# A change to a kernel

A Trainium2 kernel in Tile. Each change is traced through the code before it is run; then its result is given, and at the end why.

## The inputs

From the reference program:

~~~python
D_MODEL = 2048
BATCH = 1
SEQ = 256
DEPTH = 2
PLE_DIM = 256
POOL_EXPAND = 2
E_POOL = POOL_EXPAND * D_MODEL
POOL_WINDOWS = (2, 4, 8, 16)
N_POOL_GROUPS = len(POOL_WINDOWS)
G_POOL = E_POOL // N_POOL_GROUPS
N_HEADS = D_MODEL // 128
Q_RANK = 512
KV_RANK = 512
NOPE_DIM = 128
ROPE_DIM = 64
V_DIM = 128
QK_DIM = NOPE_DIM + ROPE_DIM
E_MLA = N_HEADS * V_DIM
ROPE_THETA = 10000.0
Q_BLOCK = 128
SM_SCALE = QK_DIM ** -0.5
NEG_INF = -1e30
EPS = 1e-6
N_POOL_LAYERS = (DEPTH + 1) // 2
N_MLA_LAYERS = DEPTH // 2
MLA_IN_DIM = Q_RANK + KV_RANK + ROPE_DIM + E_MLA
kernel_name = "hybrid_pool_mla_sandwich_ple"
_drawn_inputs = setup_inputs
def setup_inputs(seed: int = 0) -> dict:
    key = jax.random.key(seed)
    ks = jax.random.split(key, 24)
    f32 = jnp.float32
    def nrm(k, shape, fan_in):
        return jax.random.normal(k, shape, f32) * (fan_in ** -0.5)
    def gain(k, shape):
        return 1.0 + 0.02 * jax.random.normal(k, shape, f32)
    offs = jax.random.randint(ks[2], (BATCH, 1), 0, 1024, dtype=jnp.int32)
    positions = offs + jnp.arange(SEQ, dtype=jnp.int32)[None, :]
    return {
        "x": jax.random.normal(ks[0], (BATCH, SEQ, D_MODEL), f32),
        "p": jax.random.normal(ks[1], (DEPTH, BATCH, SEQ, PLE_DIM), f32),
        "positions": positions,
        "pre_norm": gain(ks[3], (DEPTH, D_MODEL)),
        "post_norm": gain(ks[4], (DEPTH, D_MODEL)),
        "pool_w_in": nrm(ks[5], (N_POOL_LAYERS, D_MODEL, 2 * E_POOL), D_MODEL),
        "pool_w_group": nrm(ks[6], (N_POOL_LAYERS, N_POOL_GROUPS, G_POOL, G_POOL), G_POOL),
        "pool_scale": gain(ks[7], (N_POOL_LAYERS, E_POOL)),
        "pool_w_out": nrm(ks[8], (N_POOL_LAYERS, E_POOL, D_MODEL), E_POOL),
        "mla_w_in": nrm(ks[9], (N_MLA_LAYERS, D_MODEL, MLA_IN_DIM), D_MODEL),
        "mla_q_norm": gain(ks[10], (N_MLA_LAYERS, Q_RANK)),
        "mla_w_uq": nrm(ks[11], (N_MLA_LAYERS, Q_RANK, N_HEADS * QK_DIM), Q_RANK),
        "mla_kv_norm": gain(ks[12], (N_MLA_LAYERS, KV_RANK)),
        "mla_w_ukv": nrm(ks[13], (N_MLA_LAYERS, KV_RANK, N_HEADS * (NOPE_DIM + V_DIM)), KV_RANK),
        "mla_w_out": nrm(ks[14], (N_MLA_LAYERS, E_MLA, D_MODEL), E_MLA),
        "ple_norm": gain(ks[15], (DEPTH, D_MODEL)),
        "ple_w_gate": nrm(ks[16], (DEPTH, D_MODEL, D_MODEL), D_MODEL),
        "ple_w_proj": nrm(ks[17], (DEPTH, PLE_DIM, D_MODEL), PLE_DIM),
    }
def setup_inputs(seed=0):
    import zlib
    import numpy as np
    out = dict(_drawn_inputs(seed))
    spreads = {}
    factors = {'post_norm': 2.795,
     'pool_scale': 3.28,
     'mla_q_norm': 5.408,
     'mla_kv_norm': 4.137,
     'ple_norm': 22.946}
    for name, (base, spread) in spreads.items():
        noise = np.random.default_rng([zlib.crc32(name.encode()), seed]).standard_normal(out[name].shape)
        drawn = base * np.exp(spread * noise) if base else spread * noise
        out[name] = __import__('jax').numpy.asarray(drawn.astype(out[name].dtype))
    for name, factor in factors.items():
        out[name] = (out[name] * factor).astype(out[name].dtype)
    return out
~~~

## The kernel

This version passes the check below.

~~~python
from contextlib import ExitStack
import numpy as np
import concourse.bass as bass
import concourse.tile as tile
from concourse import mybir
from concourse._compat import with_exitstack
F32 = mybir.dt.float32
F32R = mybir.dt.float32r
I32 = mybir.dt.int32
AF = mybir.ActivationFunctionType
ALU = mybir.AluOpType
AX = mybir.AxisListType
P = 128
D = 2048
T = 256
KD = D // P
E = 4096
GW = 1024
WINDOWS = (2, 4, 8, 16)
PLE = 256
H = 16
RQ = 512
RKV = 512
ROPE = 64
NOPE = 128
VD = 128
SM_SCALE = float((NOPE + ROPE) ** -0.5)
NEG = -1e30
EPS = 1e-6
THETA = 10000.0
PAD = 16
CH = 8
SLOTS = 56
N_TILES = 3248
KO_POOL = 4
KO_GATE = 5
KO_LAT = 5
KO_OUT = 5
TWO_PI = 6.283185307179586
C1 = 6.28125
C2 = 0.0019350051879882812
C3 = TWO_PI - C1 - C2
MAGIC = 12582912.0
V_PRE = (0, 80)
V_POST = (16, 96)
V_PLE = (32, 112)
V_SCALE = 48
V_Q = 128
V_KV = 132
NV = 136
K_INV = 0
K_SGN = 1
K_EDGE = (2, 3, 6, 13)
K_ID = 28
K_MASK = K_ID + P
NK = K_MASK + P
def _matrices(inp):
    mi = inp["mla_w_in"][0]
    kpe = mi[:, RQ + RKV : RQ + RKV + ROPE]
    uq = inp["mla_w_uq"][0].reshape(RQ, H, NOPE + ROPE)
    ukv = inp["mla_w_ukv"][0].reshape(RKV, H, NOPE + VD)
    w = {
        "pool_in": inp["pool_w_in"][0],
        "lat": mi[:, : RQ + RKV],
        "kpe": np.concatenate([kpe, kpe], 1),
        "mla_g": mi[:, RQ + RKV + ROPE :],
        "q_pe": uq[:, :, NOPE:].reshape(RQ, H * ROPE),
        "q_no": uq[:, :, :NOPE].reshape(RQ, H * NOPE),
        "k_no": ukv[:, :, :NOPE].reshape(RKV, H * NOPE),
        "v": ukv[:, :, NOPE:].reshape(RKV, H * VD),
        "out0": inp["pool_w_out"][0],
        "out1": inp["mla_w_out"][0],
    }
    for g in range(4):
        w[f"mix{g}"] = inp["pool_w_group"][0, g]
    for layer in range(2):
        w[f"proj{layer}"] = inp["ple_w_proj"][layer]
        w[f"gate{layer}"] = inp["ple_w_gate"][layer]
    return w
def _pack(inp, order):
    w = _matrices(inp)
    out = np.empty((N_TILES // CH, P, CH * P), np.float32)
    for i, (name, k, m) in enumerate(order):
        c, j = divmod(i, CH)
        out[c, :, j * P : (j + 1) * P] = w[name][k * P : (k + 1) * P, m * P : (m + 1) * P]
    return out
def _consts():
    c = np.zeros((P, NK), np.float32)
    inv = (THETA ** (-np.arange(0, ROPE, 2, dtype=np.float64) / ROPE)).astype(np.float32)
    c[:, K_INV] = np.tile(inv, 4)
    c[:, K_SGN] = np.tile(np.repeat(np.float32([-1.0, 1.0]), 32), 2)
    for w, at in zip(WINDOWS, K_EDGE):
        c[:, at : at + w - 1] = (w / np.arange(1, w, dtype=np.float64)).astype(np.float32)
    c[:, K_ID : K_ID + P] = np.eye(P, dtype=np.float32)
    q, k = np.arange(P)[:, None], np.arange(P)[None, :]
    c[:, K_MASK : K_MASK + P] = np.where(k <= q, 0.0, NEG).astype(np.float32)
    return c
@with_exitstack
def tile_trunk(ctx: ExitStack, tc: tile.TileContext, ws, xp, pp, pos, vec, cst, outT):
    nc = tc.nc
    n_chunks = ws.shape[0]
    one = ctx.enter_context(tc.tile_pool(name="one", bufs=1))
    wp = ctx.enter_context(tc.tile_pool(name="wp", bufs=1))
    ap = ctx.enter_context(tc.tile_pool(name="ap", bufs=1))
    psp = ctx.enter_context(tc.tile_pool(name="psp", bufs=8, space=bass.MemoryType.PSUM))
    uid = [0]
    def nm(s):
        uid[0] += 1
        return f"{s}_{uid[0]}"
    def matmul(*a, **k):
        tc.keep_in_program_order(nc.tensor.matmul(*a, **k))
    def transpose(*a):
        tc.keep_in_program_order(nc.tensor.transpose(*a))
    def act_tile(dt=F32R):
        return ap.tile([P, 2 * T], dt, tag="act", name=nm("act"), bufs=SLOTS)
    halves = {}
    def f_tile(kind):
        t = halves.pop(kind, None)
        if t is not None:
            return t[:, T:]
        t = halves[kind] = act_tile(F32)
        return t[:, :T]
    def own_tile(tag, bufs):
        return ap.tile([P, T], F32, tag=tag, name=nm(tag), bufs=bufs)
    def tmp_tile():
        return own_tile("tmp", 6)
    def ps_tile():
        return psp.tile([P, 2 * T], F32, tag="ps", name=nm("ps"))
    class Weights:
        AHEAD_LOAD = 4
        AHEAD_SPLIT = 3
        def __init__(self):
            self.order = []
            self.raw, self.hl = {}, {}
            self.loaded = self.cut_to = 0
        def load(self):
            c = self.loaded
            self.loaded += 1
            t = self.raw[c] = wp.tile([P, CH * P], F32, tag="raw", name=nm("raw"), bufs=5)
            n = 2 if c < 2 else 1
            s = CH * P // n
            for i in range(n):
                nc.sync.dma_start(t[:, i * s : (i + 1) * s], ws[c][:, i * s : (i + 1) * s])
        def cut(self):
            c = self.cut_to
            self.cut_to += 1
            t = self.raw.pop(c)
            hl = self.hl[c] = wp.tile([P, 2, CH * P], F32R, tag="hl", name=nm("hl"), bufs=6)
            n = 2 if c < 2 else 1
            s = CH * P // n
            for i in range(n):
                r = slice(i * s, (i + 1) * s)
                nc.scalar.copy(hl[:, 0, r], t[:, r])
                nc.vector.tensor_tensor(hl[:, 1, r], t[:, r], hl[:, 0, r].bitcast(F32), ALU.subtract)
        def take(self, *tiles):
            c, j = divmod(len(self.order), CH)
            n = len(tiles)
            assert j + n <= CH
            self.order += tiles
            if j == 0:
                self.hl.pop(c - 1, None)
                while self.loaded < min(n_chunks, c + self.AHEAD_LOAD + 1):
                    self.load()
                ahead = min(self.AHEAD_SPLIT, c)
                while self.cut_to < min(n_chunks, c + ahead + 1):
                    self.cut()
            r = slice(j * P, (j + n) * P)
            return self.hl[c][:, 0, r], self.hl[c][:, 1, r]
    W = Weights()
    vs = one.tile([P, NV], F32, name="vs")
    cs = one.tile([P, NK], F32, name="cs")
    ident = cs[:, K_ID : K_ID + P]
    ones = one.tile([P, P], F32, name="ones")
    nc.gpsimd.memset(ones, 1.0)
    mean_d = one.tile([P, 1], F32, name="mean_d")
    nc.gpsimd.memset(mean_d, 1.0 / D)
    mean_r = one.tile([P, 1], F32, name="mean_r")
    nc.gpsimd.memset(mean_r, 1.0 / RQ)
    def col(i):
        return vs[:, i : i + 1]
    def split(src, gain=None):
        t = act_tile()
        if gain is None:
            nc.scalar.copy(t[:, :T], src)
            nc.vector.tensor_tensor(t[:, T:], src, t[:, :T].bitcast(F32), ALU.subtract)
        else:
            nc.scalar.activation(t[:, :T], src, AF.Copy, scale=gain)
            nc.vector.scalar_tensor_tensor(
                t[:, T:], src, gain, t[:, :T].bitcast(F32), ALU.mult, ALU.subtract
            )
        return t
    def mm(ps, x, w, first, last):
        hi, lo = W.take(w)
        matmul(ps, hi, x, start=first, stop=False)
        matmul(ps[:, :T], lo, x[:, :T], start=False, stop=last)
    def linear(xs, name, m):
        ps = ps_tile()
        n = len(xs)
        for k, x in enumerate(xs):
            mm(ps, x, (name, k, m), k == 0, k == n - 1)
        return ps
    def linear_short(xs, name, m):
        ps = ps_tile()[:, :T]
        n = len(xs)
        for k, x in enumerate(xs):
            hi, lo = W.take((name, k, m))
            matmul(ps, hi, x[:, :T], start=k == 0, stop=False)
            matmul(ps, hi, x[:, T:], start=False, stop=False)
            matmul(ps, lo, x[:, :T], start=False, stop=k == n - 1)
        return ps
    def outer_step(pss, x, name, k, n):
        for m, ps in enumerate(pss):
            mm(ps, x, (name, k, m), k == 0, k == n - 1)
    def whole(ps, out):
        t = tmp_tile()
        nc.scalar.copy(t, ps[:, T:])
        nc.vector.tensor_tensor(out, ps[:, :T], t, ALU.add)
        return out
    def add_square(acc, t, first):
        if first:
            nc.scalar.activation(acc, t, AF.Square)
        else:
            s = tmp_tile()
            nc.scalar.activation(s, t, AF.Square)
            nc.vector.tensor_tensor(acc, acc, s, ALU.add)
    def small(dt=F32):
        return ap.tile([P, 2], dt, tag="small", name=nm("small"), bufs=8)
    def rstd_steps(accs, mean):
        ps = ps_tile()
        for b in range(2):
            for i, acc in enumerate(accs):
                matmul(
                    ps[:, b : b + 1], acc[:, b * P : (b + 1) * P], mean,
                    start=i == 0, stop=i == len(accs) - 1,
                )
        m = small()
        nc.vector.tensor_scalar(m, ps[:, 0:2], EPS, None, ALU.add)
        y = small(I32)
        nc.vector.tensor_scalar(y, m.bitcast(I32), -0.5, 1597463007.0, ALU.mult, ALU.add)
        y = y.bitcast(F32)
        for _ in range(3):
            t, u, z = small(), small(), small()
            nc.vector.tensor_tensor(t, y, y, ALU.mult)
            nc.vector.scalar_tensor_tensor(u, t, -0.5, m, ALU.mult, ALU.mult)
            nc.vector.scalar_tensor_tensor(z, u, 1.5, y, ALU.add, ALU.mult)
            y = z
        dg = own_tile("dg", 2)
        for b in range(2):
            nc.vector.tensor_scalar(dg[:, b * P : (b + 1) * P], ident, y[:, b : b + 1], None, ALU.mult)
        yield None
        ps = ps_tile()[:, :T]
        matmul(ps, ones, dg, start=True, stop=True)
        r = own_tile("rstd", 3)
        nc.scalar.copy(r, ps)
        yield r
    nc.sync.dma_start(vs, vec)
    x_t = []
    for j in range(KD // 2):
        t = act_tile(F32)
        x_t += [t[:, :T], t[:, T:]]
        if j == 0:
            nc.sync.dma_start(t[:, :T], xp[:, 0, :])
            W.load()
            nc.sync.dma_start(t[:, T:], xp[:, 1, :])
        else:
            nc.sync.dma_start(t, xp[:, 2 * j : 2 * j + 2, :])
        if j % 2 == 1:
            W.load()
    nc.scalar.dma_start(cs, cst)
    u_buf = [one.tile([P, PAD + T], F32, name=f"u{i}") for i in range(4)]
    for t in u_buf:
        nc.gpsimd.memset(t[:, :PAD], 0.0)
    n_u = [0]
    def pooled(ps, rs, g):
        w = WINDOWS[g]
        u = u_buf[n_u[0] % len(u_buf)]
        n_u[0] += 1
        t = whole(ps, tmp_tile())
        nc.vector.tensor_tensor(u[:, PAD:], t, rs, ALU.mult)
        s, n = u, PAD + T
        step = 1
        while step < w:
            z = ap.tile([P, PAD + T], F32, tag="win", name=nm("win"), bufs=3)
            lo = 2 * step - 1
            nc.vector.tensor_tensor(z[:, lo:], s[:, lo:], s[:, lo - step : n - step], ALU.add)
            s = z
            step *= 2
        e = K_EDGE[g]
        nc.vector.tensor_tensor(
            s[:, PAD : PAD + w - 1], s[:, PAD : PAD + w - 1], cs[:, e : e + w - 1], ALU.mult
        )
        d = tmp_tile()
        nc.vector.scalar_tensor_tensor(d, s[:, PAD:], 1.0 / w, u[:, PAD:], ALU.mult, ALU.subtract)
        return split(d)
    def silu_gate(ps, rs):
        t = whole(ps, tmp_tile())
        nc.vector.tensor_tensor(t, t, rs, ALU.mult)
        s = f_tile("sg")
        nc.scalar.activation(s, t, AF.Silu)
        return s
    xs, pss = [], [ps_tile() for _ in range(KO_POOL)]
    for k in range(KD):
        xs.append(split(x_t[k], col(V_PRE[0] + k)))
        outer_step(pss, xs[k], "pool_in", k, KD)
    acc = own_tile("acc", 2)
    for k in range(KD):
        add_square(acc, x_t[k], k == 0)
    rs = None
    gated = []
    for g in range(4):
        pl = []
        if g == 0:
            pss.append(linear(xs, "pool_in", KO_POOL))
            st = rstd_steps([acc], mean_d)
            next(st)
            pss.append(linear(xs, "pool_in", KO_POOL + 1))
            rs = next(st)
            for ps in pss:
                pl.append(pooled(ps, rs, g))
        while len(pl) < 8:
            pl.append(pooled(linear(xs, "pool_in", 8 * g + len(pl)), rs, g))
        sg = [silu_gate(linear(xs, "pool_in", 32 + 8 * g + i), rs) for i in range(8)]
        for i in range(8):
            ps = linear(pl, f"mix{g}", i)
            t = whole(ps, tmp_tile())
            nc.vector.scalar_tensor_tensor(t, t, col(V_SCALE + 8 * g + i), sg[i], ALU.mult, ALU.mult)
            gated.append(split(t))
    def load_p(layer):
        t = act_tile(F32)
        nc.sync.dma_start(t, pp[layer])
        return [split(t[:, :T]), split(t[:, T:])]
    def load_h():
        h = []
        for j in range(KD // 2):
            t = act_tile(F32)
            nc.sync.dma_start(t, xp[:, 2 * j : 2 * j + 2, :])
            h += [t[:, :T], t[:, T:]]
        return h
    pi = one.tile([P, T], I32, name="pi")
    nc.gpsimd.dma_start(pi, pos.partition_broadcast(P))
    cosT = one.tile([P, T], F32, name="cosT")
    sinT = one.tile([P, T], F32, name="sinT")
    def angles():
        a, n, nh, r = (tmp_tile() for _ in range(4))
        nc.vector.tensor_copy(a, pi)
        nc.vector.tensor_scalar(a, a, cs[:, K_INV : K_INV + 1], None, ALU.mult)
        nc.vector.tensor_scalar(n, a, 1.0 / TWO_PI, MAGIC, ALU.mult, ALU.add)
        nc.vector.tensor_scalar(n, n, -MAGIC, None, ALU.add)
        nc.vector.tensor_scalar(nh, n, MAGIC * 4096.0, None, ALU.add)
        nc.vector.tensor_scalar(nh, nh, -MAGIC * 4096.0, None, ALU.add)
        nc.vector.tensor_tensor(n, n, nh, ALU.subtract)
        for c in (C1, C2, C3):
            for q in (nh, n):
                nc.vector.scalar_tensor_tensor(a, q, -c, a, ALU.mult, ALU.add)
        pi_f = float(np.nextafter(np.float32(np.pi), np.float32(0)))
        nc.vector.tensor_scalar(a, a, pi_f, -pi_f, ALU.min, ALU.max)
        nc.scalar.activation(sinT, a, AF.Sin, scale=cs[:, K_SGN : K_SGN + 1])
        nc.vector.tensor_scalar(r, a, -1.0, None, ALU.mult)
        nc.vector.tensor_tensor(r, r, a, ALU.max)
        nc.vector.tensor_scalar(r, r, -1.0, TWO_PI / 4, ALU.mult, ALU.add)
        nc.scalar.activation(cosT, r, AF.Sin)
    def mixer_end(layer, src, h, pss):
        name = f"out{layer}"
        o, acc, sq = [], own_tile("acc", 2), None
        for m in range(KD):
            if m == 4:
                ps_ = load_p(layer)
            if m == 6 and h is None:
                h = load_h()
            if m == 8 and layer == 0:
                angles()
            t = f_tile("o")
            o.append(t)
            if m == KD - 1:
                ps = linear_short(src, name, m)
                sq = tmp_tile()
                nc.scalar.activation(sq, ps, AF.Square)
                nc.vector.tensor_copy(t, ps)
                continue
            whole(pss[m] if m < len(pss) else linear(src, name, m), t)
            add_square(acc, t, m == 0)
        proj = []
        def proj_tiles(n):
            for _ in range(n):
                t = f_tile("proj")
                nc.scalar.copy(t, linear_short(ps_, f"proj{layer}", len(proj)))
                proj.append(t)
        proj_tiles(2)
        st = rstd_steps([acc, sq], mean_d)
        next(st)
        proj_tiles(6)
        rs = next(st)
        proj_tiles(4)
        acc2 = own_tile("acc", 2)
        xs, pss = [], [ps_tile() for _ in range(KO_GATE)]
        for k in range(KD):
            t = tmp_tile()
            nc.vector.scalar_tensor_tensor(t, o[k], col(V_POST[layer] + k), rs, ALU.mult, ALU.mult)
            nc.vector.tensor_tensor(h[k], h[k], t, ALU.add)
            xs.append(split(h[k], col(V_PLE[layer] + k)))
            outer_step(pss, xs[k], f"gate{layer}", k, KD)
            if len(proj) < KD:
                proj_tiles(1)
        for k in range(KD):
            add_square(acc2, h[k], k == 0)
        st = rstd_steps([acc2], mean_d)
        acc3 = own_tile("acc", 2) if layer == 0 else None
        nxt = []
        pss.append(linear(xs, f"gate{layer}", KO_GATE))
        next(st)
        pss.append(linear(xs, f"gate{layer}", KO_GATE + 1))
        rs2 = next(st)
        for m in range(KD):
            last = m == KD - 1
            z = tmp_tile()
            if last:
                nc.vector.tensor_tensor(z, linear_short(xs, f"gate{layer}", m), rs2, ALU.mult)
            else:
                ps = pss[m] if m < len(pss) else linear(xs, f"gate{layer}", m)
                whole(ps, z)
                nc.vector.tensor_tensor(z, z, rs2, ALU.mult)
            nc.scalar.activation(z, z, AF.Sigmoid)
            nc.vector.tensor_tensor(z, proj[m], z, ALU.mult)
            nc.vector.tensor_tensor(h[m], h[m], z, ALU.add)
            if layer == 0:
                nxt.append(split(h[m], col(V_PRE[1] + m)))
                add_square(acc3, h[m], m == 0)
            else:
                nc.sync.dma_start(outT[m], h[m])
        return h, nxt, acc3
    h, xs, acc = mixer_end(0, gated, None, [])
    def rope(x, out):
        sw = tmp_tile()
        for b in range(4):
            s = b ^ 1
            nc.scalar.copy(sw[32 * b : 32 * b + 32, :], x[32 * s : 32 * s + 32, :])
        t = tmp_tile()
        nc.vector.tensor_tensor(t, x, cosT, ALU.mult)
        nc.vector.tensor_tensor(sw, sw, sinT, ALU.mult)
        nc.vector.tensor_tensor(out, t, sw, ALU.add)
        return out
    pss = [ps_tile() for _ in range(KO_LAT)]
    for k in range(KD):
        outer_step(pss, xs[k], "lat", k, KD)
    st = rstd_steps([acc], mean_d)
    pss.append(linear(xs, "lat", KO_LAT))
    next(st)
    pss.append(linear(xs, "lat", KO_LAT + 1))
    rs = next(st)
    lat, accs = [], [own_tile("acc", 2), own_tile("acc", 2)]
    def latent(m):
        ps = pss[m] if m < len(pss) else linear(xs, "lat", m)
        t = whole(ps, tmp_tile())
        z = f_tile("lat")
        nc.vector.tensor_tensor(z, t, rs, ALU.mult)
        add_square(accs[m // 4], z, m % 4 == 0)
        lat.append(z)
    for m in range(8):
        latent(m)
    def normed(i, r, gain):
        out = []
        for m in range(4):
            z = lat[4 * i + m]
            nc.vector.tensor_tensor(z, z, r, ALU.mult)
            out.append(split(z, col(gain + m)))
        return out
    t = whole(linear(xs, "kpe", 0), tmp_tile())
    kraw = f_tile("k")
    nc.vector.tensor_tensor(kraw, t, rs, ALU.mult)
    kro = f_tile("k")
    rope(kraw, kro)
    kpe = []
    for b in range(2):
        t = f_tile("kpe")
        o = P // 2 * (1 - b)
        nc.gpsimd.memset(t[o : o + P // 2, :], 0.0)
        i = P // 2 * b
        nc.scalar.copy(t[i : i + P // 2, :], kro[i : i + P // 2, :])
        kpe.append(t)
    sg = []
    def gates(n):
        for _ in range(n):
            sg.append(silu_gate(linear(xs, "mla_g", len(sg)), rs))
    gates(3)
    st = [rstd_steps([a], mean_r) for a in accs]
    next(st[0])
    next(st[1])
    gates(1)
    ql = normed(0, next(st[0]), V_Q)
    kvl = normed(1, next(st[1]), V_KV)
    gates(2)
    qr = []
    for m in range(8):
        t = whole(linear(ql, "q_pe", m), tmp_tile())
        qr.append(rope(t, f_tile("qr")))
    gates(H - len(sg))
    maskr = one.tile([P, P], F32R, name="maskr")
    nc.scalar.copy(maskr, cs[:, K_MASK : K_MASK + P])
    identr = one.tile([P, P], F32R, name="identr")
    nc.scalar.copy(identr, ident)
    v = {}
    BLOCKS = ((0, P), (P, 2 * P))
    def values(g):
        pss = [ps_tile(), ps_tile()]
        for k in range(4):
            hi, lo = W.take(*[("v", k, 4 * g + i) for i in range(4)])
            for b, ps in enumerate(pss):
                xh = kvl[k][:, b * P : (b + 1) * P]
                xl = kvl[k][:, T + b * P : T + (b + 1) * P]
                matmul(ps, xh, hi, start=k == 0, stop=False)
                matmul(ps, xl, hi, start=False, stop=False)
                matmul(ps, xh, lo, start=False, stop=k == 3)
        for b, ps in enumerate(pss):
            t = v[g, b] = act_tile(F32)
            nc.scalar.copy(t, ps)
    def scores(h, qn, kn):
        ps = ps_tile()
        for b, (o, n) in enumerate(BLOCKS):
            q = slice(b * P, (b + 1) * P)
            d = ps[:, o : o + n]
            matmul(d, qn[:, q], kn[:, :n], start=True, stop=False)
            matmul(d, qr[h // 2][:, q], kpe[h % 2][:, :n], start=False, stop=False)
            matmul(ps[:, o + n - P : o + n], identr, maskr, start=False, stop=True)
        mx = ap.tile([P, 2], F32, tag="mx", name=nm("mx"), bufs=4)
        sm = ap.tile([P, 2], F32, tag="mx", name=nm("mx"), bufs=4)
        pr = act_tile(F32)
        for b, (o, n) in enumerate(BLOCKS):
            nc.vector.tensor_reduce(mx[:, b : b + 1], ps[:, o : o + n], AX.X, ALU.max)
        nc.vector.tensor_scalar(mx, mx, -SM_SCALE, None, ALU.mult)
        for b, (o, n) in enumerate(BLOCKS):
            nc.scalar.activation(
                pr[:, o : o + n], ps[:, o : o + n], AF.Exp,
                bias=mx[:, b : b + 1], scale=SM_SCALE, accum_out=sm[:, b : b + 1],
            )
        nc.vector.reciprocal(sm, sm)
        for b, (o, n) in enumerate(BLOCKS):
            nc.vector.tensor_scalar(
                pr[:, o : o + n], pr[:, o : o + n], sm[:, b : b + 1], None, ALU.mult
            )
        return pr
    def flip(pr):
        ps = ps_tile()
        for b in range(3):
            transpose(ps[:, b * P : (b + 1) * P], pr[:, b * P : (b + 1) * P], ident)
        pt = act_tile(F32)
        nc.scalar.copy(pt[:, : 3 * P], ps[:, : 3 * P])
        return pt
    def attend(h, pt):
        po = ps_tile()[:, :T]
        g, c = divmod(h, 4)
        vc = slice(c * VD, (c + 1) * VD)
        matmul(po, v[g, 0][:, vc], pt[:, :T], start=True, stop=False)
        matmul(po[:, P:], v[g, 1][:, vc], pt[:, T : 3 * P], start=False, stop=True)
        z = tmp_tile()
        nc.vector.tensor_tensor(z, po, sg[h], ALU.mult)
        return split(z)
    gated = []
    pss = None
    n_out = 0
    def out_steps(n):
        nonlocal n_out
        for _ in range(n):
            outer_step(pss, gated[n_out], "out1", n_out, H)
            n_out += 1
    qn, kn, prs, pts = {}, {}, {}, {}
    for i in range(H + 2):
        if i < H:
            if i % 4 == 0:
                values(i // 4)
            qn[i] = whole(linear(ql, "q_no", i), f_tile("qn"))
        else:
            if i == H:
                pss = [ps_tile() for _ in range(KO_OUT)]
            out_steps(3)
        if i >= 3:
            gated.append(attend(i - 3, pts.pop(i - 3)))
        if 1 <= i <= H:
            prs[i - 1] = scores(i - 1, qn.pop(i - 1), kn.pop(i - 1))
        if i >= 2:
            pts[i - 2] = flip(prs.pop(i - 2))
        if i < H:
            kn[i] = whole(linear(kvl, "k_no", i), f_tile("kn"))
        else:
            out_steps(3)
    gated.append(attend(H - 1, pts.pop(H - 1)))
    out_steps(H - n_out)
    mixer_end(1, gated, h, pss)
    assert len(W.order) == N_TILES
    return W.order
def kernel(**inputs):
    import concourse.bacc as bacc
    from concourse.bass_utils import run_bass_kernel_spmd
    a = {n: np.asarray(v) for n, v in inputs.items()}
    def vec(x):
        return x.reshape(-1, P).T
    vecs = [
        a["pre_norm"][0], a["post_norm"][0], a["ple_norm"][0], a["pool_scale"][0],
        a["pre_norm"][1], a["post_norm"][1], a["ple_norm"][1], a["mla_q_norm"][0], a["mla_kv_norm"][0],
    ]
    arrays = {
        "xp": np.ascontiguousarray(a["x"][0].T.reshape(KD, P, T).transpose(1, 0, 2)),
        "pp": np.ascontiguousarray(a["p"][:, 0].transpose(0, 2, 1).reshape(2, 2, P, T).transpose(0, 2, 1, 3)),
        "pos": np.ascontiguousarray(a["positions"].reshape(T)),
        "vec": np.ascontiguousarray(np.concatenate([vec(x) for x in vecs], 1)),
        "cst": _consts(),
    }
    nc = bacc.Bacc("TRN2", target_bir_lowering=False, num_devices=1)
    ws = nc.dram_tensor("ws", (N_TILES // CH, P, CH * P), F32, kind="ExternalInput").ap()
    aps = [
        nc.dram_tensor(n, x.shape, mybir.dt.from_np(x.dtype), kind="ExternalInput").ap()
        for n, x in arrays.items()
    ]
    out = nc.dram_tensor("outT", (KD, P, T), F32, kind="ExternalOutput").ap()
    with tile.TileContext(nc, schedule_with_timeline_sim=True) as tc:
        order = tile_trunk(tc, ws, *aps, out)
    arrays["ws"] = _pack(a, order)
    r = run_bass_kernel_spmd(nc, [arrays], core_ids=[0])
    o = r.results[0]["outT"].reshape(D, T)
    return np.ascontiguousarray(o.T).reshape(1, T, D)
~~~

## The check

Each version is built for the chip and then run in the instruction-level simulator with its race detector on. The run must end, and the outputs must be finite and agree with the reference within bounds. A version can fail by a data race, a semaphore race, a deadlock, NaN or inf, wrong values, a read of memory that it has not written, or a refusal by the build. The simulator fills memory that was never written with NaN and refuses most reads of bytes that still belong to an earlier tile. Tile gives a tile its slot at its first write; tiles of one tag take their slots in the order in which the code first writes them, while other ready work may be reordered; a deadlock over slots is found when the kernel is built. The race detector takes semaphore waits and drains, with what follows from them, as order. Queue order serves between TensorE's matmuls and transposes, except in the row-tile case below; on another engine it does not order a compute instruction's write after an earlier compute instruction's read, whatever the distance. It also counts as data races, when nothing orders them, two engines on one PSUM bank and 32-partition quadrant, reads included; two matmuls from different row tiles of one tiling mode into one bank and quadrant; and two Pool instructions in which different Q7 cores both read or both write the same 16 partitions, the cores being counted from each operand's start partition. A wait on an engine's compute instruction covers its earlier compute instructions. Most reads of SBUF or PSUM bytes last written under another tensor's name are refused, padding included.

## Change 1, to the kernel above

~~~diff
--- before.py
+++ after.py
@@ -30,7 +30,7 @@
 THETA = 10000.0
 PAD = 16
 CH = 8
-SLOTS = 56
+SLOTS = 54
 N_TILES = 3248
 KO_POOL = 4
 KO_GATE = 5
@@ -107,10 +107,18 @@
     def nm(s):
         uid[0] += 1
         return f"{s}_{uid[0]}"
-    def matmul(*a, **k):
-        tc.keep_in_program_order(nc.tensor.matmul(*a, **k))
-    def transpose(*a):
-        tc.keep_in_program_order(nc.tensor.transpose(*a))
+    class InOrder:
+        def __init__(self, engine, on):
+            self.engine, self.on = engine, on
+        def __getattr__(self, op):
+            def emit(*a, **k):
+                i = getattr(self.engine, op)(*a, **k)
+                if self.on:
+                    tc.keep_in_program_order(i)
+            return emit
+    pe, act, dve = InOrder(nc.tensor, True), InOrder(nc.scalar, False), InOrder(nc.vector, False)
+    def in_order(on):
+        act.on = dve.on = on
     def act_tile(dt=F32R):
         return ap.tile([P, 2 * T], dt, tag="act", name=nm("act"), bufs=SLOTS)
     halves = {}
@@ -127,16 +135,17 @@
     def ps_tile():
         return psp.tile([P, 2 * T], F32, tag="ps", name=nm("ps"))
     class Weights:
-        AHEAD_LOAD = 4
-        AHEAD_SPLIT = 3
+        AHEAD_LOAD = 8
+        AHEAD_SPLIT = 5
         def __init__(self):
             self.order = []
             self.raw, self.hl = {}, {}
             self.loaded = self.cut_to = 0
+            self.pause = False
         def load(self):
             c = self.loaded
             self.loaded += 1
-            t = self.raw[c] = wp.tile([P, CH * P], F32, tag="raw", name=nm("raw"), bufs=5)
+            t = self.raw[c] = wp.tile([P, CH * P], F32, tag="raw", name=nm("raw"), bufs=4)
             n = 2 if c < 2 else 1
             s = CH * P // n
             for i in range(n):
@@ -145,13 +154,13 @@
             c = self.cut_to
             self.cut_to += 1
             t = self.raw.pop(c)
-            hl = self.hl[c] = wp.tile([P, 2, CH * P], F32R, tag="hl", name=nm("hl"), bufs=6)
+            hl = self.hl[c] = wp.tile([P, 2, CH * P], F32R, tag="hl", name=nm("hl"), bufs=7)
             n = 2 if c < 2 else 1
             s = CH * P // n
             for i in range(n):
                 r = slice(i * s, (i + 1) * s)
-                nc.scalar.copy(hl[:, 0, r], t[:, r])
-                nc.vector.tensor_tensor(hl[:, 1, r], t[:, r], hl[:, 0, r].bitcast(F32), ALU.subtract)
+                act.copy(hl[:, 0, r], t[:, r])
+                dve.tensor_tensor(hl[:, 1, r], t[:, r], hl[:, 0, r].bitcast(F32), ALU.subtract)
         def take(self, *tiles):
             c, j = divmod(len(self.order), CH)
             n = len(tiles)
@@ -161,9 +170,10 @@
                 self.hl.pop(c - 1, None)
                 while self.loaded < min(n_chunks, c + self.AHEAD_LOAD + 1):
                     self.load()
-                ahead = min(self.AHEAD_SPLIT, c)
-                while self.cut_to < min(n_chunks, c + ahead + 1):
-                    self.cut()
+                ahead = 1 if self.pause else min(self.AHEAD_SPLIT, c)
+                for _ in range(2):
+                    if self.cut_to < min(n_chunks, c + ahead + 1):
+                        self.cut()
             r = slice(j * P, (j + n) * P)
             return self.hl[c][:, 0, r], self.hl[c][:, 1, r]
     W = Weights()
@@ -181,77 +191,78 @@
     def split(src, gain=None):
         t = act_tile()
         if gain is None:
-            nc.scalar.copy(t[:, :T], src)
-            nc.vector.tensor_tensor(t[:, T:], src, t[:, :T].bitcast(F32), ALU.subtract)
+            act.copy(t[:, :T], src)
+            dve.tensor_tensor(t[:, T:], src, t[:, :T].bitcast(F32), ALU.subtract)
         else:
-            nc.scalar.activation(t[:, :T], src, AF.Copy, scale=gain)
-            nc.vector.scalar_tensor_tensor(
+            act.activation(t[:, :T], src, AF.Copy, scale=gain)
+            dve.scalar_tensor_tensor(
                 t[:, T:], src, gain, t[:, :T].bitcast(F32), ALU.mult, ALU.subtract
             )
         return t
     def mm(ps, x, w, first, last):
         hi, lo = W.take(w)
-        matmul(ps, hi, x, start=first, stop=False)
-        matmul(ps[:, :T], lo, x[:, :T], start=False, stop=last)
+        pe.matmul(ps, hi, x, start=first, stop=False)
+        pe.matmul(ps[:, :T], lo, x[:, :T], start=False, stop=last)
     def linear(xs, name, m):
         ps = ps_tile()
         n = len(xs)
         for k, x in enumerate(xs):
             mm(ps, x, (name, k, m), k == 0, k == n - 1)
         return ps
+    def mm_short(ps, x, w, first, last):
+        hi, lo = W.take(w)
+        pe.matmul(ps, hi, x[:, :T], start=first, stop=False)
+        pe.matmul(ps, hi, x[:, T:], start=False, stop=False)
+        pe.matmul(ps, lo, x[:, :T], start=False, stop=last)
     def linear_short(xs, name, m):
         ps = ps_tile()[:, :T]
-        n = len(xs)
         for k, x in enumerate(xs):
-            hi, lo = W.take((name, k, m))
-            matmul(ps, hi, x[:, :T], start=k == 0, stop=False)
-            matmul(ps, hi, x[:, T:], start=False, stop=False)
-            matmul(ps, lo, x[:, :T], start=False, stop=k == n - 1)
+            mm_short(ps, x, (name, k, m), k == 0, k == len(xs) - 1)
         return ps
     def outer_step(pss, x, name, k, n):
         for m, ps in enumerate(pss):
             mm(ps, x, (name, k, m), k == 0, k == n - 1)
     def whole(ps, out):
         t = tmp_tile()
-        nc.scalar.copy(t, ps[:, T:])
-        nc.vector.tensor_tensor(out, ps[:, :T], t, ALU.add)
+        act.copy(t, ps[:, T:])
+        dve.tensor_tensor(out, ps[:, :T], t, ALU.add)
         return out
     def add_square(acc, t, first):
         if first:
-            nc.scalar.activation(acc, t, AF.Square)
+            act.activation(acc, t, AF.Square)
         else:
             s = tmp_tile()
-            nc.scalar.activation(s, t, AF.Square)
-            nc.vector.tensor_tensor(acc, acc, s, ALU.add)
+            act.activation(s, t, AF.Square)
+            dve.tensor_tensor(acc, acc, s, ALU.add)
     def small(dt=F32):
         return ap.tile([P, 2], dt, tag="small", name=nm("small"), bufs=8)
     def rstd_steps(accs, mean):
         ps = ps_tile()
         for b in range(2):
             for i, acc in enumerate(accs):
-                matmul(
+                pe.matmul(
                     ps[:, b : b + 1], acc[:, b * P : (b + 1) * P], mean,
                     start=i == 0, stop=i == len(accs) - 1,
                 )
         m = small()
-        nc.vector.tensor_scalar(m, ps[:, 0:2], EPS, None, ALU.add)
+        dve.tensor_scalar(m, ps[:, 0:2], EPS, None, ALU.add)
         y = small(I32)
-        nc.vector.tensor_scalar(y, m.bitcast(I32), -0.5, 1597463007.0, ALU.mult, ALU.add)
+        dve.tensor_scalar(y, m.bitcast(I32), -0.5, 1597463007.0, ALU.mult, ALU.add)
         y = y.bitcast(F32)
         for _ in range(3):
             t, u, z = small(), small(), small()
-            nc.vector.tensor_tensor(t, y, y, ALU.mult)
-            nc.vector.scalar_tensor_tensor(u, t, -0.5, m, ALU.mult, ALU.mult)
-            nc.vector.scalar_tensor_tensor(z, u, 1.5, y, ALU.add, ALU.mult)
+            dve.tensor_tensor(t, y, y, ALU.mult)
+            dve.scalar_tensor_tensor(u, t, -0.5, m, ALU.mult, ALU.mult)
+            dve.scalar_tensor_tensor(z, u, 1.5, y, ALU.add, ALU.mult)
             y = z
         dg = own_tile("dg", 2)
         for b in range(2):
-            nc.vector.tensor_scalar(dg[:, b * P : (b + 1) * P], ident, y[:, b : b + 1], None, ALU.mult)
+            dve.tensor_scalar(dg[:, b * P : (b + 1) * P], ident, y[:, b : b + 1], None, ALU.mult)
         yield None
         ps = ps_tile()[:, :T]
-        matmul(ps, ones, dg, start=True, stop=True)
+        pe.matmul(ps, ones, dg, start=True, stop=True)
         r = own_tile("rstd", 3)
-        nc.scalar.copy(r, ps)
+        act.copy(r, ps)
         yield r
     nc.sync.dma_start(vs, vec)
     x_t = []
@@ -276,27 +287,27 @@
         u = u_buf[n_u[0] % len(u_buf)]
         n_u[0] += 1
         t = whole(ps, tmp_tile())
-        nc.vector.tensor_tensor(u[:, PAD:], t, rs, ALU.mult)
+        dve.tensor_tensor(u[:, PAD:], t, rs, ALU.mult)
         s, n = u, PAD + T
         step = 1
         while step < w:
             z = ap.tile([P, PAD + T], F32, tag="win", name=nm("win"), bufs=3)
             lo = 2 * step - 1
-            nc.vector.tensor_tensor(z[:, lo:], s[:, lo:], s[:, lo - step : n - step], ALU.add)
+            dve.tensor_tensor(z[:, lo:], s[:, lo:], s[:, lo - step : n - step], ALU.add)
             s = z
             step *= 2
         e = K_EDGE[g]
-        nc.vector.tensor_tensor(
+        dve.tensor_tensor(
             s[:, PAD : PAD + w - 1], s[:, PAD : PAD + w - 1], cs[:, e : e + w - 1], ALU.mult
         )
         d = tmp_tile()
-        nc.vector.scalar_tensor_tensor(d, s[:, PAD:], 1.0 / w, u[:, PAD:], ALU.mult, ALU.subtract)
+        dve.scalar_tensor_tensor(d, s[:, PAD:], 1.0 / w, u[:, PAD:], ALU.mult, ALU.subtract)
         return split(d)
     def silu_gate(ps, rs):
         t = whole(ps, tmp_tile())
-        nc.vector.tensor_tensor(t, t, rs, ALU.mult)
+        dve.tensor_tensor(t, t, rs, ALU.mult)
         s = f_tile("sg")
-        nc.scalar.activation(s, t, AF.Silu)
+        act.activation(s, t, AF.Silu)
         return s
     xs, pss = [], [ps_tile() for _ in range(KO_POOL)]
     for k in range(KD):
@@ -323,7 +334,7 @@
         for i in range(8):
             ps = linear(pl, f"mix{g}", i)
             t = whole(ps, tmp_tile())
-            nc.vector.scalar_tensor_tensor(t, t, col(V_SCALE + 8 * g + i), sg[i], ALU.mult, ALU.mult)
+            dve.scalar_tensor_tensor(t, t, col(V_SCALE + 8 * g + i), sg[i], ALU.mult, ALU.mult)
             gated.append(split(t))
     def load_p(layer):
         t = act_tile(F32)
@@ -342,23 +353,23 @@
     sinT = one.tile([P, T], F32, name="sinT")
     def angles():
         a, n, nh, r = (tmp_tile() for _ in range(4))
-        nc.vector.tensor_copy(a, pi)
-        nc.vector.tensor_scalar(a, a, cs[:, K_INV : K_INV + 1], None, ALU.mult)
-        nc.vector.tensor_scalar(n, a, 1.0 / TWO_PI, MAGIC, ALU.mult, ALU.add)
-        nc.vector.tensor_scalar(n, n, -MAGIC, None, ALU.add)
-        nc.vector.tensor_scalar(nh, n, MAGIC * 4096.0, None, ALU.add)
-        nc.vector.tensor_scalar(nh, nh, -MAGIC * 4096.0, None, ALU.add)
-        nc.vector.tensor_tensor(n, n, nh, ALU.subtract)
+        dve.tensor_copy(a, pi)
+        dve.tensor_scalar(a, a, cs[:, K_INV : K_INV + 1], None, ALU.mult)
+        dve.tensor_scalar(n, a, 1.0 / TWO_PI, MAGIC, ALU.mult, ALU.add)
+        dve.tensor_scalar(n, n, -MAGIC, None, ALU.add)
+        dve.tensor_scalar(nh, n, MAGIC * 4096.0, None, ALU.add)
+        dve.tensor_scalar(nh, nh, -MAGIC * 4096.0, None, ALU.add)
+        dve.tensor_tensor(n, n, nh, ALU.subtract)
         for c in (C1, C2, C3):
             for q in (nh, n):
-                nc.vector.scalar_tensor_tensor(a, q, -c, a, ALU.mult, ALU.add)
+                dve.scalar_tensor_tensor(a, q, -c, a, ALU.mult, ALU.add)
         pi_f = float(np.nextafter(np.float32(np.pi), np.float32(0)))
-        nc.vector.tensor_scalar(a, a, pi_f, -pi_f, ALU.min, ALU.max)
-        nc.scalar.activation(sinT, a, AF.Sin, scale=cs[:, K_SGN : K_SGN + 1])
-        nc.vector.tensor_scalar(r, a, -1.0, None, ALU.mult)
-        nc.vector.tensor_tensor(r, r, a, ALU.max)
-        nc.vector.tensor_scalar(r, r, -1.0, TWO_PI / 4, ALU.mult, ALU.add)
-        nc.scalar.activation(cosT, r, AF.Sin)
+        dve.tensor_scalar(a, a, pi_f, -pi_f, ALU.min, ALU.max)
+        act.activation(sinT, a, AF.Sin, scale=cs[:, K_SGN : K_SGN + 1])
+        dve.tensor_scalar(r, a, -1.0, None, ALU.mult)
+        dve.tensor_tensor(r, r, a, ALU.max)
+        dve.tensor_scalar(r, r, -1.0, TWO_PI / 4, ALU.mult, ALU.add)
+        act.activation(cosT, r, AF.Sin)
     def mixer_end(layer, src, h, pss):
         name = f"out{layer}"
         o, acc, sq = [], own_tile("acc", 2), None
@@ -374,8 +385,8 @@
             if m == KD - 1:
                 ps = linear_short(src, name, m)
                 sq = tmp_tile()
-                nc.scalar.activation(sq, ps, AF.Square)
-                nc.vector.tensor_copy(t, ps)
+                act.activation(sq, ps, AF.Square)
+                dve.tensor_copy(t, ps)
                 continue
             whole(pss[m] if m < len(pss) else linear(src, name, m), t)
             add_square(acc, t, m == 0)
@@ -383,8 +394,10 @@
         def proj_tiles(n):
             for _ in range(n):
                 t = f_tile("proj")
-                nc.scalar.copy(t, linear_short(ps_, f"proj{layer}", len(proj)))
+                act.copy(t, linear_short(ps_, f"proj{layer}", len(proj)))
                 proj.append(t)
+        in_order(True)
+        W.pause = True
         proj_tiles(2)
         st = rstd_steps([acc, sq], mean_d)
         next(st)
@@ -392,36 +405,42 @@
         rs = next(st)
         proj_tiles(4)
         acc2 = own_tile("acc", 2)
-        xs, pss = [], [ps_tile() for _ in range(KO_GATE)]
+        xs, pss = [], [ps_tile()[:, :T] for _ in range(KO_GATE)]
+        def close(k):
+            dve.scalar_tensor_tensor(
+                xs[k][:, T:], h[k], col(V_PLE[layer] + k), xs[k][:, :T].bitcast(F32), ALU.mult, ALU.subtract
+            )
+            for m, ps in enumerate(pss):
+                mm_short(ps, xs[k], (f"gate{layer}", k, m), k == 0, k == KD - 1)
         for k in range(KD):
             t = tmp_tile()
-            nc.vector.scalar_tensor_tensor(t, o[k], col(V_POST[layer] + k), rs, ALU.mult, ALU.mult)
-            nc.vector.tensor_tensor(h[k], h[k], t, ALU.add)
-            xs.append(split(h[k], col(V_PLE[layer] + k)))
-            outer_step(pss, xs[k], f"gate{layer}", k, KD)
-            if len(proj) < KD:
-                proj_tiles(1)
+            dve.scalar_tensor_tensor(t, o[k], col(V_POST[layer] + k), rs, ALU.mult, ALU.mult)
+            dve.tensor_tensor(h[k], h[k], t, ALU.add)
+            xs.append(act_tile())
+            act.activation(xs[k][:, :T], h[k], AF.Copy, scale=col(V_PLE[layer] + k))
+            if k > 0:
+                close(k - 1)
+            if k == 1:
+                W.pause = False
+        close(KD - 1)
         for k in range(KD):
             add_square(acc2, h[k], k == 0)
+        in_order(False)
         st = rstd_steps([acc2], mean_d)
         acc3 = own_tile("acc", 2) if layer == 0 else None
         nxt = []
-        pss.append(linear(xs, f"gate{layer}", KO_GATE))
+        for _ in range(2):
+            pss.append(linear_short(xs, f"gate{layer}", len(pss)))
         next(st)
-        pss.append(linear(xs, f"gate{layer}", KO_GATE + 1))
+        proj_tiles(KD - len(proj))
         rs2 = next(st)
         for m in range(KD):
-            last = m == KD - 1
+            ps = pss[m] if m < len(pss) else linear_short(xs, f"gate{layer}", m)
             z = tmp_tile()
-            if last:
-                nc.vector.tensor_tensor(z, linear_short(xs, f"gate{layer}", m), rs2, ALU.mult)
-            else:
-                ps = pss[m] if m < len(pss) else linear(xs, f"gate{layer}", m)
-                whole(ps, z)
-                nc.vector.tensor_tensor(z, z, rs2, ALU.mult)
-            nc.scalar.activation(z, z, AF.Sigmoid)
-            nc.vector.tensor_tensor(z, proj[m], z, ALU.mult)
-            nc.vector.tensor_tensor(h[m], h[m], z, ALU.add)
+            dve.tensor_tensor(z, ps, rs2, ALU.mult)
+            act.activation(z, z, AF.Sigmoid)
+            dve.tensor_tensor(z, proj[m], z, ALU.mult)
+            dve.tensor_tensor(h[m], h[m], z, ALU.add)
             if layer == 0:
                 nxt.append(split(h[m], col(V_PRE[1] + m)))
                 add_square(acc3, h[m], m == 0)
@@ -433,11 +452,11 @@
         sw = tmp_tile()
         for b in range(4):
             s = b ^ 1
-            nc.scalar.copy(sw[32 * b : 32 * b + 32, :], x[32 * s : 32 * s + 32, :])
+            act.copy(sw[32 * b : 32 * b + 32, :], x[32 * s : 32 * s + 32, :])
         t = tmp_tile()
-        nc.vector.tensor_tensor(t, x, cosT, ALU.mult)
-        nc.vector.tensor_tensor(sw, sw, sinT, ALU.mult)
-        nc.vector.tensor_tensor(out, t, sw, ALU.add)
+        dve.tensor_tensor(t, x, cosT, ALU.mult)
+        dve.tensor_tensor(sw, sw, sinT, ALU.mult)
+        dve.tensor_tensor(out, t, sw, ALU.add)
         return out
     pss = [ps_tile() for _ in range(KO_LAT)]
     for k in range(KD):
@@ -452,7 +471,7 @@
         ps = pss[m] if m < len(pss) else linear(xs, "lat", m)
         t = whole(ps, tmp_tile())
         z = f_tile("lat")
-        nc.vector.tensor_tensor(z, t, rs, ALU.mult)
+        dve.tensor_tensor(z, t, rs, ALU.mult)
         add_square(accs[m // 4], z, m % 4 == 0)
         lat.append(z)
     for m in range(8):
@@ -461,12 +480,12 @@
         out = []
         for m in range(4):
             z = lat[4 * i + m]
-            nc.vector.tensor_tensor(z, z, r, ALU.mult)
+            dve.tensor_tensor(z, z, r, ALU.mult)
             out.append(split(z, col(gain + m)))
         return out
     t = whole(linear(xs, "kpe", 0), tmp_tile())
     kraw = f_tile("k")
-    nc.vector.tensor_tensor(kraw, t, rs, ALU.mult)
+    dve.tensor_tensor(kraw, t, rs, ALU.mult)
     kro = f_tile("k")
     rope(kraw, kro)
     kpe = []
@@ -475,7 +494,7 @@
         o = P // 2 * (1 - b)
         nc.gpsimd.memset(t[o : o + P // 2, :], 0.0)
         i = P // 2 * b
-        nc.scalar.copy(t[i : i + P // 2, :], kro[i : i + P // 2, :])
+        act.copy(t[i : i + P // 2, :], kro[i : i + P // 2, :])
         kpe.append(t)
     sg = []
     def gates(n):
@@ -495,9 +514,9 @@
         qr.append(rope(t, f_tile("qr")))
     gates(H - len(sg))
     maskr = one.tile([P, P], F32R, name="maskr")
-    nc.scalar.copy(maskr, cs[:, K_MASK : K_MASK + P])
+    act.copy(maskr, cs[:, K_MASK : K_MASK + P])
     identr = one.tile([P, P], F32R, name="identr")
-    nc.scalar.copy(identr, ident)
+    act.copy(identr, ident)
     v = {}
     BLOCKS = ((0, P), (P, 2 * P))
     def values(g):
@@ -507,52 +526,52 @@
             for b, ps in enumerate(pss):
                 xh = kvl[k][:, b * P : (b + 1) * P]
                 xl = kvl[k][:, T + b * P : T + (b + 1) * P]
-                matmul(ps, xh, hi, start=k == 0, stop=False)
-                matmul(ps, xl, hi, start=False, stop=False)
-                matmul(ps, xh, lo, start=False, stop=k == 3)
+                pe.matmul(ps, xh, hi, start=k == 0, stop=False)
+                pe.matmul(ps, xl, hi, start=False, stop=False)
+                pe.matmul(ps, xh, lo, start=False, stop=k == 3)
         for b, ps in enumerate(pss):
             t = v[g, b] = act_tile(F32)
-            nc.scalar.copy(t, ps)
+            act.copy(t, ps)
     def scores(h, qn, kn):
         ps = ps_tile()
         for b, (o, n) in enumerate(BLOCKS):
             q = slice(b * P, (b + 1) * P)
             d = ps[:, o : o + n]
-            matmul(d, qn[:, q], kn[:, :n], start=True, stop=False)
-            matmul(d, qr[h // 2][:, q], kpe[h % 2][:, :n], start=False, stop=False)
-            matmul(ps[:, o + n - P : o + n], identr, maskr, start=False, stop=True)
+            pe.matmul(d, qn[:, q], kn[:, :n], start=True, stop=False)
+            pe.matmul(d, qr[h // 2][:, q], kpe[h % 2][:, :n], start=False, stop=False)
+            pe.matmul(ps[:, o + n - P : o + n], identr, maskr, start=False, stop=True)
         mx = ap.tile([P, 2], F32, tag="mx", name=nm("mx"), bufs=4)
         sm = ap.tile([P, 2], F32, tag="mx", name=nm("mx"), bufs=4)
         pr = act_tile(F32)
         for b, (o, n) in enumerate(BLOCKS):
-            nc.vector.tensor_reduce(mx[:, b : b + 1], ps[:, o : o + n], AX.X, ALU.max)
-        nc.vector.tensor_scalar(mx, mx, -SM_SCALE, None, ALU.mult)
+            dve.tensor_reduce(mx[:, b : b + 1], ps[:, o : o + n], AX.X, ALU.max)
+        dve.tensor_scalar(mx, mx, -SM_SCALE, None, ALU.mult)
         for b, (o, n) in enumerate(BLOCKS):
-            nc.scalar.activation(
+            act.activation(
                 pr[:, o : o + n], ps[:, o : o + n], AF.Exp,
                 bias=mx[:, b : b + 1], scale=SM_SCALE, accum_out=sm[:, b : b + 1],
             )
-        nc.vector.reciprocal(sm, sm)
+        dve.reciprocal(sm, sm)
         for b, (o, n) in enumerate(BLOCKS):
-            nc.vector.tensor_scalar(
+            dve.tensor_scalar(
                 pr[:, o : o + n], pr[:, o : o + n], sm[:, b : b + 1], None, ALU.mult
             )
         return pr
     def flip(pr):
         ps = ps_tile()
         for b in range(3):
-            transpose(ps[:, b * P : (b + 1) * P], pr[:, b * P : (b + 1) * P], ident)
+            pe.transpose(ps[:, b * P : (b + 1) * P], pr[:, b * P : (b + 1) * P], ident)
         pt = act_tile(F32)
-        nc.scalar.copy(pt[:, : 3 * P], ps[:, : 3 * P])
+        act.copy(pt[:, : 3 * P], ps[:, : 3 * P])
         return pt
     def attend(h, pt):
         po = ps_tile()[:, :T]
         g, c = divmod(h, 4)
         vc = slice(c * VD, (c + 1) * VD)
-        matmul(po, v[g, 0][:, vc], pt[:, :T], start=True, stop=False)
-        matmul(po[:, P:], v[g, 1][:, vc], pt[:, T : 3 * P], start=False, stop=True)
+        pe.matmul(po, v[g, 0][:, vc], pt[:, :T], start=True, stop=False)
+        pe.matmul(po[:, P:], v[g, 1][:, vc], pt[:, T : 3 * P], start=False, stop=True)
         z = tmp_tile()
-        nc.vector.tensor_tensor(z, po, sg[h], ALU.mult)
+        dve.tensor_tensor(z, po, sg[h], ALU.mult)
         return split(z)
     gated = []
     pss = None
~~~

### Trace

1. Hunks in the diff's order.
- `SLOTS` 56 to 54: tag `act`, 2 KiB a slot.
- `InOrder` wraps the three engines. `pe` is always kept in program order, `act` and `dve` only after `in_order(True)`.
- `Weights`: `AHEAD_LOAD` 4 to 8, `AHEAD_SPLIT` 3 to 5, new `pause`. Tag `raw` goes 5 to 4 buffers (4 KiB each), tag `hl` 6 to 7 (8 KiB each), and at most two cuts are made per chunk.
- `split`, `mm`, `whole`, `add_square`, `rstd_steps`, `pooled`, `silu_gate`, `angles`, `rope`, the latents and attention: renames to the wrappers. `mm_short` is factored out of `linear_short`.
- `mixer_end`: `in_order(True)` and `W.pause = True` before the projections. Gate accumulators become `[:, :T]`. `close(k)` trails `xs` by one step, the last four projections move behind the first half of the statistics, and every gate column uses the short form.

2. Wrapper. `__getattr__` runs only for missing names, and `engine` and `on` are set in `__init__`. `emit` returns nothing. Does a caller use a returned instruction? Calls such as `act.copy(t, ps[:, T:])` and `pe.matmul(...)` are bare statements. Nothing in `tile_trunk` rebinds `act`, `dve` or `pe`; `"act"` is only a tag string. Operands, engines and dtypes of the renamed calls are unchanged.

3. Space. `raw` loses 4096 bytes per partition, `hl` gains 8192, and `act` loses 2 × 2048 = 4096. The net is zero.

4. Cut schedule. At chunk c=0, `ahead` is 0, so cut 0 is made and `cut_to` is 1. At c=1 the limit is 3: cuts 1, 2. At c=2: 3, 4. At c=3: 5, 6. At c=4: 7, 8. At c=5: 9, 10. At c=6 the limit is 12 and one cut follows, so steady state is `cut_to` = c+6. In a pause the limit is c+2, so `cut_to` drifts down but never under c+2. After it, two cuts per chunk catch up. `self.hl[c]` therefore always exists. `raw.pop(c)` finds its entry because `loaded` is at least min(406, c+9).

5. `hl` slots. The furthest cut at chunk c is c+5, and it needs the slot of chunk c-2. All matmuls on that chunk stand earlier in the code. Chunks c-1 to c+5 are seven tiles for seven slots, so every wait looks backward.

6. `raw` slots. Can eight chunks of look-ahead jam in four slots? The x loop makes five loads before any cut. Load 4 waits for cut 0, which is written later, so this wait looks forward. Cut 0 needs only raw 0 and an `hl` slot. In general load c needs cut c-4, and its only reader is cut c, which comes after cut c-4. If cuts 0 to c-1 are done, every earlier raw tile is released and load c can start. No cycle forms.

7. Do blocked loads hold back other sync DMAs in a cycle? Even if that queue kept code order, load c+8, made at chunk c, needs cut c+4, which in steady state is already written because `cut_to` reaches c+6. `load_p` and `load_h` fall at m=4 and m=6, before the pause. All x loads come before load 4, which is made after the j=7 transfer, and `cst` uses the scalar queue. Closed.

8. `act` slots against 54.
- Pool group g=3, before mixing: `xs` 16, `gated` 24, `pl` 8, `sg` 16/2... corrected: `sg` is 8 halves, thus 4 tiles. The total is 52.
- Mixing g=3: `gated` up to 32, `pl` 8, `sg` 4, total 44, with `xs` already read.
- `mixer_end(0)`: `gated` 32, `o` 8, `h` 8, the p splits 2, total 50. The raw p tile exists around m=4, when `o` is at 2 or 3 tiles.
- Gate loop: `o` 8, `h` 8, p splits 2, `proj` 6, `xs` 16, total 40.
- Final loop: `xs` 16, `h` 8, `proj` 8, `nxt` 16, total 48.
- Latent phase: `h` 8, `xs` 16, `kpe` 1, `sg` 8, `ql` 4, `kvl` 4, `qr` 4, total 45.
- Attention near i=12: `h` 8, `kpe` 1, `ql`+`kvl` 8, `qr` at most 4, `sg` about 4, `v` 4, `gated` 9, and a few of `qn`, `kn`, `pr`, `pt`: about 45.

The peak 52 fits in 54. Half-tiles come in even numbers per kind.

9. PSUM slots. Five gate accumulators are first written in `close(0)`, after the 12 projections have been copied out. `linear_short` runs twice: seven held. `next(st)` takes the eighth, freed by `dve.tensor_scalar(m, ps[:, 0:2], ...)`. `proj_tiles(4)` takes and frees the eighth four times, then the `ones` matmul takes it and `act.copy(r, ps)` frees it. Loop m=0 then frees `pss[0]`, and m=7 allocates anew. Never nine.

10. Forced order. Could an ordered ACT or DVE instruction wait on one behind it? At k=0: DVE writes `t` and `h[0]`, ACT writes `xs[0][:, :T]`. At k=1: the same for 1, then `close(0)` writes `xs[0][:, T:]` and issues five columns of matmuls. At k=7 `close(6)` runs; `close(15)` ends it. Each input comes from an earlier line. Cuts inside `take` wait on the loads of step 6 and on `hl` tiles of step 5. The other tags (`tmp`, `small` at most four live of eight, `acc`, `dg`, `rstd`) are also satisfied by earlier lines. The code order on PE, ACT and DVE is itself a feasible schedule, with the raw loads free to wait on the sync queue.

11. `close(k)` closures. `xs` and `pss` are the locals rebound just before; `k` is its own parameter. `xs[k]` gets its low half before `mm_short` reads `x[:, T:]`. The high half has been written by `act.activation` with the same gain. `h[k]` is not changed until the final loop, so the low part is the exact remainder.

12. Accumulation. `mm_short` starts at k=0 with `start=first` over columns 0 to 255, then adds hi·lo and lo·hi. Each accumulator has its own 2 KiB bank, so one start does not clear another's bits; the Trainium skill (PSUM) says `first_mm` clears the whole bank in the quadrants written. The later writes cover the same columns. The sum holds the same three products that `whole` added before. Nothing reads columns 256 to 511.

13. Weight order. Gate: 5·16 + 2·16 + 9·16 = 256 tiles. Projections: 2+6+4+4 = 16 columns of 2 tiles, 32. Both match the old counts, so 3248 holds and the four-tile take for `v` keeps its alignment. `_pack` follows the recorded order.

14. New readers. `dve.tensor_tensor(z, ps, rs2, ALU.mult)` has one PSUM and one SBUF input; the Trainium skill (PSUM) permits one PSUM tensor to VectorE. It waits for the bank's last matmul, and no other engine touches that bank. `proj[m]` is complete for all 16 before the loop, and `rs2` is set by `next(st)`.

15. Forecast. No fault stands. The riskiest new access is the DMA write of raw tile 4 and later into a slot still awaiting a later-written cut. It closes through `t = self.raw.pop(c)` with both reads in `cut`, each cut needing only its own raw tile and older `hl` slots. What is left is how `keep_in_program_order` acts on ACT and DVE, whose body is not printed; the printed order gives it no cycle. A pass is expected.

Verdict before the run: it passes the check (chance of passing: 88 in 100).

### Result

The version passed the check.

## Why change 1 passed

A near version deadlocked:

~~~text
DeadlockException: Deadlock detected!
Tile ps_1216_7075 (needed by I-7076, InstMatmult from kernel.py::115) is waiting for a slot of tag 'ps' of pool 'psp' (bufs=8); all of that tag's slots are held by ps_1104_6384, ps_1105_6385, ps_1106_6386, ps_1107_6387, ps_1108_6388, ps_1188_6870, ps_1193_6929, ps_1211_7016.
Tile hl_1251_7238 (needed by I-7239, InstTensorCopy from kernel.py::115) is waiting for a slot of tag 'hl' of pool 'wp' (bufs=7); all of that tag's slots are held by hl_1192_6902, hl_1195_6932, hl_1197_6961, hl_1213_7019, hl_1215_7048, hl_1243_7168, hl_1245_7197.
[cut]
~~~

From that version to this one:

~~~diff
--- before.py
+++ after.py
@@ -413,6 +413,4 @@
             for m, ps in enumerate(pss):
                 mm_short(ps, xs[k], (f"gate{layer}", k, m), k == 0, k == KD - 1)
-            if len(proj) < KD:
-                proj_tiles(1)
         for k in range(KD):
             t = tmp_tile()
@@ -435,5 +433,5 @@
             pss.append(linear_short(xs, f"gate{layer}", len(pss)))
         next(st)
-        pss.append(linear_short(xs, f"gate{layer}", len(pss)))
+        proj_tiles(KD - len(proj))
         rs2 = next(st)
         for m in range(KD):
~~~

The tightest place is PSUM between the two halves of the gate statistics, where tag `ps` has eight slots. Five gate accumulators and two from `for _ in range(2):` make seven. The statistics tile is the eighth, and `dve.tensor_scalar(m, ps[:, 0:2], EPS, None, ALU.add)` frees it. Then `proj_tiles(KD - len(proj))` takes one slot at a time, and each `act.copy` gives it back. The `ones` matmul therefore finds the eighth slot free.

The near version had a third `pss.append(linear_short(...))` there. All eight slots then held gate sums whose reader, `dve.tensor_tensor(z, ps, rs2, ALU.mult)`, needs `rs2`. That value comes from `act.copy(r, ps)` on a ninth tile. The message matches: `ps_1216_7075`, needed by a matmul, waits for a slot of tag `ps`. The holders are five tiles in sequence, `ps_1104_6384` to `ps_1108_6388`, likely the accumulators, and `ps_1188_6870`, `ps_1193_6929` and `ps_1211_7016`, likely the three short columns. The stuck `hl_1251_7238` is likely a consequence, since later matmuls are kept in program order behind the blocked one.

The deciding rule is that a slot returns only after its tile's last access, here its last read; the message shows the slots still held.

On a chip. No chip run of this version is shown, and a pass in the simulator leaves that open.

The trace in hindsight. Step 9 decided it: seven held, the statistics tile eighth, four projections passing through that slot, then the `ones` matmul, "Never nine". That is the count the near version breaks. Recounts agree for step 3 (8192 added, 4096 + 4096 removed), step 4 (`cut_to` = c+6 from c=5), step 8 (52 of 54) and step 13 (80 + 32 + 144 = 256 gate tiles, 32 projection tiles). Step 15 ranked the `raw` slots as riskiest, but the near run shows that PSUM was a real danger. The pass settles its open doubt about keeping ACT and DVE in program order, whose body is not printed, as far as the build and simulator go.

To carry over. When accumulators are held until a statistic is ready, count the PSUM tiles whose reader needs that statistic and add the tile that produces it. Work placed in the gap should free its slot without the statistic, unless that count leaves a slot to spare for it.
